# A change to a kernel

A Trainium2 kernel in raw Bass. Each change is traced through the code before it is run; then its result is given, and at the end why.

## The inputs

From the reference program:

~~~python
D_MODEL = 1024
BATCH = 1
SEQ = 256
DEPTH = 2
CHUNK = 64
Q_BLOCK = 128
EPS = 1e-6
SB_HEAD_DIM = 64
SB_WIDTH = D_MODEL // 2
SB_HEADS = SB_WIDTH // SB_HEAD_DIM
CONV_WIDTH = D_MODEL // 2
CONV_KERNEL = 31
EVEN_IN = 3 * SB_WIDTH + 2 * CONV_WIDTH
EVEN_MIX = SB_WIDTH + CONV_WIDTH
DIFF_HEAD_DIM = 64
DIFF_HEADS = D_MODEL // (2 * DIFF_HEAD_DIM)
DIFF_V_DIM = 2 * DIFF_HEAD_DIM
DIFF_QK_WIDTH = DIFF_HEADS * 2 * DIFF_HEAD_DIM
ODD_IN = 2 * DIFF_QK_WIDTH + DIFF_HEADS * DIFF_V_DIM
ODD_MIX = DIFF_HEADS * DIFF_V_DIM
ALIBI_MAX_EXP = 8.0
N_GROUPS = 4
EXPERTS_PER_GROUP = 8
N_EXPERTS = N_GROUPS * EXPERTS_PER_GROUP
TOP_K = 2
D_EXPERT = D_MODEL // 2
MOE_BLOCK = 256
N_EVEN = (DEPTH + 1) // 2
N_ODD = DEPTH // 2
kernel_name = "hybrid_stickbreak_conformer_diffattn_hmoe"
~~~

The reference program's inputs, by name, type and shape:

~~~text
x: float32 [1, 256, 1024]
c: float32 [1, 1024]
w_ada: float32 [2, 1024, 6144]
b_ada: float32 [2, 6144]
mix_norm_g: float32 [2, 1024]
ffn_norm_g: float32 [2, 1024]
even_w_in: float32 [1, 1024, 2560]
conv_b_glu: float32 [1, 1024]
conv_dw: float32 [1, 31, 512]
conv_dw_b: float32 [1, 512]
conv_ln_g: float32 [1, 512]
conv_ln_b: float32 [1, 512]
even_w_out: float32 [1, 1024, 1024]
odd_w_in: float32 [1, 1024, 3072]
qk_norm_q: float32 [1, 64]
qk_norm_k: float32 [1, 64]
lambda_q1: float32 [1, 64]
lambda_k1: float32 [1, 64]
lambda_q2: float32 [1, 64]
lambda_k2: float32 [1, 64]
diff_sub_g: float32 [1, 128]
odd_w_out: float32 [1, 1024, 1024]
moe_w_group: float32 [2, 1024, 4]
moe_b_group: float32 [2, 4]
moe_w_router: float32 [2, 1024, 32]
moe_b_router: float32 [2, 32]
moe_w_gate: float32 [2, 32, 1024, 512]
moe_w_up: float32 [2, 32, 1024, 512]
moe_w_down: float32 [2, 32, 512, 1024]
~~~

## The kernel

This version passes the check below. Parts that the changes do not touch are left out, as marked.

~~~python
import math
from contextlib import ExitStack
import concourse.bass as bass
from concourse import mybir
P = 128
F32 = mybir.dt.float32
BF16 = mybir.dt.bfloat16
I32 = mybir.dt.int32
U32 = mybir.dt.uint32
ALU = mybir.AluOpType
ACT = mybir.ActivationFunctionType
AX = mybir.AxisListType
# ... lines 13 to 16 left out
SIGMOID_FLOOR = -43.0
def build_trunk(nc, x, c, w_ada, b_ada, mix_norm_g, ffn_norm_g, even_w_in, conv_b_glu, conv_dw, conv_dw_b,
# ... lines 19 to 21 left out
    _, S, D = x.shape
    TB = S // P
    KD = D // P
    TAPS, CONV = conv_dw.shape[1:]
    CB = CONV // P
    PAD = TAPS - 1
    HD = 64
    NPAIR = (even_w_in.shape[2] - 2 * CONV) // 3 // P
    NH = D // P
    NG = moe_w_group.shape[2]
    NE, _, F = moe_w_gate.shape[1:]
# ... lines 33 to 36 left out
    EP = NE // WIDE
# ... lines 38 to 42 left out
    HALF = 512
    RING = 4
    ADA_FIRST = 6
    UNROLL = 2
    QUARTER = KD * F // 4
    FIRST_ORDER = (1, 2, 3, 0)
    ctx = ExitStack()
    with ctx:
        def sb(name, shape, dt=F32):
            return ctx.enter_context(nc.sbuf_tensor(name, shape, dt))
        def sem(name):
            return ctx.enter_context(nc.semaphore(name))
        RINGT = sb("weight_ring", [P, RING, 8 * 1024])
        X = sb("x_tokens", [P, TB, D])
        HT = sb("h_or_mix_T", [P, KD, S])
        GATE = sb("gate_rows", [P, 2, D])
        PART = sb("ada_partials", [P, 4, 256])
        SHIFT = sb("shift", [P, 4, KD])
        SCALE = sb("scale", [P, 4, KD])
        GAIN = sb("norm_gain", [P, 4, KD])
        BADA = sb("ada_bias", [P, 12, KD])
        CCOL = sb("cond_cols", [P, 3, KD])
        IDENT = sb("ident", [P, P])
# ... lines 66 to 68 left out
        BEFORE = sb("before", [P, P], BF16)
# ... lines 70 to 75 left out
        CV1 = sb("conv_taps", [P, TAPS * CB])
        CV2 = sb("small_cols", [P, 32])
# ... lines 78 to 82 left out
        STAT = sb("norm_stat", [P, 6])
        OWN = sb("own_column", [P, 32])
# ... lines 85 to 112 left out
        XN = part_of(4096, TB, KD, P)
# ... lines 114 to 116 left out
        CIN = part_of(3072, CB, S + PAD)
        CSQ = part_of(3072, CB, S)
        CACC = part_of(4288, CB, S)
# ... lines 120 to 124 left out
        CROW = part_of(6848, 2, P)
        CREP = part_of(8640, KD, 32)
# ... lines 127 to 137 left out
        PICK = part_of(8960, KD, 32)
# ... lines 139 to 151 left out
        PS = ctx.enter_context(nc.psum_tensor("psum", [P, 8, 512], F32))
        slab_in = [sem(f"slab_in_{i}") for i in range(RING)]
        rest_in = [sem(f"rest_in_{i}") for i in range(RING)]
# ... lines 155 to 157 left out
        norm_in = [sem("norm_in_0"), sem("norm_in_1")]
        router_in = sem("router_in")
        router_packed = sem("router_packed")
        rows_in = sem("rows_in")
        vectors_in = sem("vectors_in")
        gate_bias_in = sem("gate_bias_in")
        pool_step = sem("pool_step")
        consts_ready = sem("consts_ready")
        dve_step = sem("dve_step")
        act_step = sem("act_step")
# ... lines 168 to 173 stand in the diff
        ada_ready = sem("ada_ready")
        rows_turned = sem("rows_turned")
        cols_ready = sem("cols_ready")
        norm_stat = sem("norm_stat")
        xn_ready = sem("xn_ready")
        xn_turned = sem("xn_turned")
        h_dve = sem("h_dve")
        h_act = sem("h_act")
        proj_done = sem("proj_done")
        qkv_out = sem("qkv_out")
        glu_out = sem("glu_out")
# ... lines 185 to 206 left out
        wout_done = sem("wout_done")
# ... lines 208 to 265 left out
        ADA_BANK = (4, 5, 4, 5, 5, 3, 5, 4, 4, 5, 4, 5)
        JOIN_BANK = {2: 4, 5: 4, 8: 4, 11: 5}
        COPIED = (2, 6, 7, 5, 8, 11)
        PART_SLOT = {2: 0, 6: 2, 7: 3, 5: 1, 8: 0, 11: 1}
        ADA_HEAD = ADA_ORDER[:8]
        def sums_by(n):
            return ADA_ORDER.index(n) + 1
        def copies_by(n):
# ... lines 274 to 285 stand in the diff
        GROUP = 6 * UNROLL // RING
        ADDS = 4 * (EP + 1) + 1
        SPOT = ([slab[2] for slab in head_slabs] + list(TURNS[0]) * (6 * EP // RING)
                + [slab[2] for slab in mid_slabs] + list(TURNS[1]) * (6 * EP // RING))
        def place(n):
            return RINGT[:, SPOT[n], :]
        def home(n, half):
            for start in MOE0:
                if start <= n < start + 6 * EP:
                    return (SPOT[n], 0) if half else (SPOT[n - 1] if n > start else TURNS[0][RING - 1], 1)
            return SPOT[n], half
        def region(n, half):
            spot, at = home(n, half)
            return RINGT[:, spot, at * KD * F:(at + 1) * KD * F]
        def filled(n, half):
            spot, at = home(n, half)
            return (slab_in, rest_in)[at][spot]
        def landed(n, half):
            return 16 * sum(home(m, h) == home(n, half) for m in range(n + 1) for h in range(2)
                            if (m, h) <= (n, half) and not (m in MOE0 and h == 0))
        def occupant(n):
            return max(m for m in range(n) if SPOT[m] == SPOT[n])
        def slab_index(kind, arg):
            for n, s in enumerate(head_slabs):
                if s[:2] == (kind, arg):
                    return n
            for n, s in enumerate(mid_slabs):
# ... lines 313 to 324 stand in the diff
        gate_src = moe_w_gate.rearrange("l e (p k) f -> l p e (k f)", k=KD)
        up_src = moe_w_up.rearrange("l e (p k) f -> l p e (k f)", k=KD)
        down_src = moe_w_down.rearrange("l e (p k) n -> l p e (k n)", k=KF)
        def wide(n, cols=1024):
            return place(n)[:, 0:KD * cols].rearrange("p (k n) -> p k n", k=KD)
        def expert_slab(w):
            return RINGT[:, w, 0:KD * F]
# ... lines 332 to 340 left out
        def overflow_loads(sp, L):
            m = more[L]
            sp.wait_ge(count_ready, L + 1)
            count = sp.value_load(CNTI[0:1, 0:1], min_val=0, max_val=S)
            with sp.If(count > SLOT):
                with sp.Fori(0, ROUNDS) as r:
                    with sp.Fori(0, NE) as q:
                        step = r * NE + q
                        sp.wait_ge(down_done, 2 * EP * (L + 1))
                        sp.wait_ge(m["slots"], step * 4 + 4)
                        for w, src in enumerate((gate_src, up_src, down_src)):
                            sp.dma_start(expert_slab(w), src[L, :, bass.ds(q, 1), :].rearrange("p e n -> p (e n)")).then_inc(m["slabs"], 16)
                sp.wait_ge(m["added"], 4 * NE * ROUNDS)
        @block.sync
        def _(sp):
            def load_fixed(n, kind, arg, free=None, rest_free=None):
# ... lines 357 to 367 stand in the diff
                if free is not None:
                    sp.wait_ge(*free)
                sp.dma_start(dst[:, 0:first], src[:, 0:first]).then_inc(slab_in[SPOT[n]], 16)
# ... lines 371 to 376 stand in the diff
                src = (gate_src, up_src, down_src)[k % 6 // 2]
                sp.dma_start(region(n, half).rearrange("p (e n) -> p e n", e=1),
                             src[L, :, bass.ds(quad * WIDE + (k % 2 * 2 + half), 1), :]).then_inc(filled(n, half), 16)
            def load_quarter(L, k, half):
                n = MOE0[L] + k
                at = (2 * (k % 2) + half) * QUARTER
                src, quad = (gate_src, 0) if k < 2 else (down_src, EP - 1)
                first = k + half == 0
                sp.dma_start(by_quarter(EXTRA if first else region(n, half)),
                             src[L, :, quad * WIDE:(quad + 1) * WIDE, at:at + QUARTER]).then_inc(
                    extra_in if first else filled(n, half), 16)
            def load_experts(L):
# ... lines 389 to 393 left out
                for k in range(2):
                    if L == 0:
                        sp.wait_ge(*head_slabs[occupant(MOE0[0] + k)][3:])
                    else:
                        sp.wait_ge(*mid_slabs[occupant(MOE0[1] + k) - MID0][3:])
                    load_first(k, 1)
                    load_first(k + 1, 0)
                sp.wait_ge(*((conv_out, 1), (scores_done, NH))[L])
                load_first(0, 0)
                sp.wait_ge(out_half, L + 1)
                load_first(2, 1)
                for half in ((1, 0), (0, 1))[L]:
                    if half == 0:
                        sp.wait_ge(wout_done, 4 * (L + 1))
                        load_first(3, 0)
                    else:
                        sp.wait_ge(ada_half, L + 1)
                        load_first(3, 1)
                sp.wait_ge(ada_summed, sums_by((5, 11)[L]))
                load_first(4, 0)
                sp.wait_ge(first_quarters, 3 * L + 1)
                load_unit(L, 4, 1, 0)
                for half in range(2):
                    sp.wait_ge(first_quarters, 3 * L + 2 + half)
                    load_unit(L, 5, half, 0)
                def follow(turn, k):
                    sp.wait_ge(*slab_free(k % 6 // 2, turn * UNROLL + (EP * L + k // 6 + 1)))
# ... lines 421 to 424 left out
                with sp.Fori(0, EP // UNROLL - 2) as i:
                    for k in range(6 * UNROLL):
                        follow(i + 1, k)
                for k in range(6 * UNROLL - RING - 2):
                    follow(EP // UNROLL - 1, k)
                for k in range(LAST - RING, LAST + 2 - RING):
                    sp.wait_ge(*slab_free(k % 6 // 2, EP * (L + 1)))
                    for half in range(2):
# ... lines 433 to 450 stand in the diff
                m = occupant(MID0 + n)
                if m >= MID0:
                    frees = (mid_slabs[m - MID0][3:], None)
                else:
                    frees = (((up_done, EP), None), ((up_done, EP), (last_quarters, 1)),
                             ((last_quarters, 2), (last_quarters, 3)), ((down_done, 2 * EP), None))[n]
                load_fixed(MID0 + n, *mid_slabs[n][:2], *frees)
            load_experts(1)
            overflow_loads(sp, 1)
            for u in range(4):
                h, t = divmod(u, 2)
                sp.wait_ge(x_added, 2 * ADDS - 4 + u + 1)
                sp.dma_start(out[0, t * P:(t + 1) * P, h * HALF:(h + 1) * HALF],
                             X[:, t, h * HALF:(h + 1) * HALF]).then_inc(out_stored, 16)
            sp.wait_ge(out_stored, 16 * 4)
        @block.gpsimd
        def _(pool):
            g = nc.gpsimd
            steps = [0]
            def link(ins):
                steps[0] += 1
                ins.then_inc(pool_step, 1)
                pool.wait_ge(pool_step, steps[0])
# ... lines 474 to 509 left out
            def zero_fills(L):
                pool.wait_ge(x_mixed, 4 * L + 1)
                g.memset(YS[:, :], 0.0).then_inc(y_ready, 2)
                pool.wait_ge(ada_summed, sums_by((5, 11)[L]))
                g.memset(SWT[:, :, :, :], 0.0).then_inc(x_added, 1)
            zero_fills(0)
            for h in range(NH):
                if h == 0:
                    pool.wait_ge(qk_out, 16)
                    pool.wait_ge(cols_ready, 4)
# ... lines 520 to 525 left out
        def _(act):
            a = nc.scalar
            steps = [0]
            def link(ins):
                steps[0] += 1
                ins.then_inc(act_step, 1)
                act.wait_ge(act_step, steps[0])
            def load_vectors(pairs, arrived):
# ... lines 534 to 539 stand in the diff
                    (CROW[12:16, 1, :], conv_ln_g[0].rearrange("(b c) -> b c", c=P)),
                    (CROW[16:20, 1, :], conv_ln_b[0].rearrange("(b c) -> b c", c=P)),
                    (CROW[20:21, 1, :], diff_sub_g)]
            rows += [(CROW[r:r + 1, 1, h * HD:(h + 1) * HD], v)
# ... lines 544 to 549 stand in the diff
            def norm_statistics(stage, t):
                if stage:
                    act.wait_ge(x_added, ADDS - 1 + t)
                link(a.activation(XN[:, t, :, :].rearrange("p k q -> p (k q)"), X[:, t, :], ACT.Square,
                                  accum_out=STAT[:, t:t + 1]))
                link(a.activation(STAT[:, 2 + t:3 + t], STAT[:, t:t + 1], ACT.Ln, scale=1.0 / D, bias=EPSC[:, 0:1]))
                a.activation(STAT[:, 2 + t:3 + t], STAT[:, 2 + t:3 + t], ACT.Exp, scale=-0.5).then_inc(norm_stat, 1)
            def halves_statistics():
                for u in range(4):
# ... lines 559 to 564 left out
                    else:
                        link(a.activation(STAT[:, 2 + t:3 + t], STAT[:, t:t + 1], ACT.Ln, scale=1.0, bias=STAT[:, 4 + t:5 + t]))
                        a.activation(STAT[:, 2 + t:3 + t], STAT[:, 2 + t:3 + t], ACT.Exp, scale=-0.5).then_inc(norm_stat, 1)
            def mixed_statistics(L, t):
# ... lines 569 to 575 left out
                a.activation(STAT[:, 2 + t:3 + t], STAT[:, 2 + t:3 + t], ACT.Exp, scale=-0.5).then_inc(norm_stat, 1)
            def take_turned(stage, t):
                act.wait_ge(xn_turned, 4 * stage + 2 * t + 2)
                bank = turned_banks(stage, t)[1]
                a.copy(HT[:, KD // 2:KD, t * P:(t + 1) * P], PS[:, bank, :].rearrange("p (k q) -> p k q", q=P)).then_inc(h_act, 1)
            def modulate(stage, t):
                act.wait_ge(ada_ready, 3 * stage + 2)
                act.wait_ge(xn_turned, 4 * stage + 2 * t + 2)
                bank = turned_banks(stage, t)[1]
# ... lines 585 to 587 left out
                ins.then_inc(h_act, 1)
            def copy_partials(n):
                act.wait_ge(ada_summed, sums_by(n))
                a.copy(PART[:, PART_SLOT[n], :], PS[:, ADA_BANK[n], 0:256]).then_inc(ada_copied, 1)
# ... lines 592 to 609 left out
            def take_projection(u):
                act.wait_ge(proj_done, u + 1)
# ... lines 612 to 622 left out
            act.wait_ge(glu_out, 8)
# ... lines 624 to 637 left out
            def take_heads(i):
                act.wait_ge(pv_done, i + 1)
                a.copy(HT[:, i, :], PS[:, 7, 0:S]).then_inc(heads_out, 1)
# ... lines 641 to 657 left out
            a.activation(CSQ[:, :, :], CACC[:, :, :], ACT.Square).then_inc(conv_squared, 1)
# ... lines 659 to 664 left out
            def moe(L):
                stage = 2 * L + 1
                for t in range(TB):
# ... lines 668 to 670 left out
                    a.activation(XN[:, t, :, :], X[:, t, :].rearrange("p (q k) -> p k q", k=KD), ACT.Identity,
                                 scale=STAT[:, 2 + t:3 + t]).then_inc(xn_ready, 1)
                if L == 0:
                    act.dma_start(GATE[:, 0, :], b_ada[1, 2 * D:3 * D].partition_broadcast(P)).then_inc(gate_bias_in, 16)
# ... lines 675 to 718 left out
            act.dma_start(GATE[:, 1, :], b_ada[1, 5 * D:6 * D].partition_broadcast(P)).then_inc(gate_bias_in, 16)
# ... lines 720 to 731 left out
            for u in range(20):
                if u < 18:
                    act.wait_ge(proj_done, 18 + u + 1)
# ... lines 735 to 745 left out
                if u >= 18:
                    exps(u - 18)
                    act.wait_ge(proj_done, 18 + u + 1)
                if u >= 16:
                    v = u - 16
                    a.copy(Vo[:, v // 2, (v % 2) * HALF:(v % 2 + 1) * HALF], PS[:, 6 + u % 2, :]).then_inc(v_out, 1)
# ... lines 752 to 771 left out
        def _(dve):
            v = nc.vector
            steps = [0]
            def link(ins):
                steps[0] += 1
                ins.then_inc(dve_step, 1)
                dve.wait_ge(dve_step, steps[0])
            dve.wait_ge(cond_in, 16)
            v.tensor_scalar(CCOL[:, 1, :], CCOL[:, 0, :], SIGMOID_FLOOR, None, ALU.max).then_inc(cond_negated, 1)
# ... lines 781 to 784 left out
            v.tensor_copy(CREP[:, :, :], CCOL[:, 1, :].unsqueeze(2).broadcast_to([P, KD, 32])).then_inc(cond_in_place, 1)
            def take_modulation(n):
                L, j = divmod(n, 6)
                st = 2 * L + j // 3
                if j % 3 < 2:
                    if n in COPIED:
                        dve.wait_ge(ada_copied, copies_by(n))
                        sums, picked = PART[:, PART_SLOT[n], :], PART[:, 0, :].rearrange("p (k q) -> p k q", k=KD)
                    else:
                        dve.wait_ge(ada_summed, sums_by(n))
                        sums, picked = PS[:, ADA_BANK[n], 0:256], PICK
                    link(v.tensor_tensor(picked.rearrange("p k q -> p q k"), sums.rearrange("p (q k) -> p q k", k=KD),
                                         OWN[:, :].unsqueeze(2).broadcast_to([P, 32, KD]), ALU.mult))
                    link(v.tensor_reduce((SHIFT, SCALE)[j % 3][:, st, :], picked, AX.X, ALU.add))
                if j in (0, 3):
                    v.tensor_tensor(SHIFT[:, st, :], SHIFT[:, st, :], BADA[:, n, :], ALU.add).then_inc(ada_ready, 1)
                elif j in (1, 4):
                    link(v.tensor_tensor(SCALE[:, st, :], SCALE[:, st, :], BADA[:, n, :], ALU.add))
                    v.scalar_tensor_tensor(out=SCALE[:, st, :], in0=SCALE[:, st, :], scalar=1.0, in1=GAIN[:, st, :],
                                           op0=ALU.add, op1=ALU.mult).then_inc(ada_ready, 1)
                else:
                    dve.wait_ge(ada_joined, n // 3 + 1)
                    row = GATE[:, j // 3, :]
                    if L == 0:
                        dve.wait_ge(vectors_in, 16 * N_VECTORS)
                    else:
                        dve.wait_ge(gate_bias_in, 32)
                    link(v.tensor_tensor(row[:, 0:HALF], PS[:, 6, :], row[:, 0:HALF], ALU.add))
# ... lines 813 to 822 stand in the diff
                    ins = v.tensor_scalar(HT[:, k, t * P:(t + 1) * P], PS[:, bank, k * P:(k + 1) * P], SCALE[:, stage, k:k + 1],
                                          SHIFT[:, stage, k:k + 1], ALU.mult, ALU.add)
                ins.then_inc(h_dve, 1)
            def add_mixed(L, t):
                dve.wait_ge(ada_ready, 9 if L else 3)
                for h in range(2):
                    u = 2 * t + h
                    dve.wait_ge(wout_done, 4 * L + u + 1)
                    y = PS[:, mixed_banks[u], :]
                    link(v.tensor_tensor(y, y, GATE[:, 0, h * HALF:(h + 1) * HALF], ALU.mult))
                    xs = X[:, t, h * HALF:(h + 1) * HALF]
                    v.tensor_tensor(xs, y, xs, ALU.add).then_inc(x_mixed, 1)
            dve.wait_ge(consts_ready, 1)
# ... lines 836 to 860 stand in the diff
                link(v.tensor_tensor(CIN[:, :, PAD:PAD + S], CIN[:, :, PAD:PAD + S], CACC[:, :, :], ALU.mult))
            def conv_taps(lo, hi):
                for j in range(lo, hi):
                    for b in range(CB):
                        src = CIN[:, b, j:j + S]
                        tap = CV1[:, j * CB + b:j * CB + b + 1]
                        if j == 0:
                            ins = v.tensor_scalar(CACC[:, b, :], src, tap, CV2[:, 8 + b:9 + b], ALU.mult, ALU.add)
                        else:
                            dve.wait_ge(conv_done, CB * (j - 1) + b + 1)
                            ins = v.scalar_tensor_tensor(out=CACC[:, b, :], in0=src, scalar=tap, in1=CACC[:, b, :],
# ... lines 872 to 926 left out
            v.memset(NDIST[0:HD, P + 3 * HD:3 * P], NEG).then_inc(cols_ready, 1)
# ... lines 928 to 943 left out
            def moe(L):
                stage = 2 * L + 1
                for t in range(TB):
                    add_mixed(L, t)
                    if t == 0:
                        dve.wait_ge(router_packed, 2)
                        dve.wait_ge(ada_ready, 3 * stage + 2)
# ... lines 951 to 953 left out
                    v.tensor_copy(HT[:, 0:KD // 2, t * P:(t + 1) * P],
                                  PS[:, turned_banks(stage, t)[0], :].rearrange("p (k q) -> p k q", q=P)).then_inc(h_dve, 1)
# ... lines 956 to 1078 left out
                with dve.If(count > SLOT):
                    v.tensor_scalar(RANK[:, :, :], RANK[:, :, :], float(SLOT2 - SLOT), None, ALU.add).then_inc(m["dve"], 1)
                    with dve.Fori(0, ROUNDS) as r:
                        at = r * (per_round + per_one * NE) + 1
                        dve.wait_ge(m["dve"], at)
                        v.tensor_scalar(RANK[:, :, :], RANK[:, :, :], -float(SLOT2), None, ALU.add).then_inc(m["dve"], 1)
                        for n, f in enumerate(slot_positions()):
                            dve.wait_ge(m["dve"], at + n + 1)
                            f().then_inc(m["dve"], 1)
                        dve.wait_ge(m["dve"], at + 7)
                        v.tensor_copy(CNT[:, :], CNT[:, :]).then_inc(m["dve"], 1)
                        with dve.Fori(0, NE) as q:
# ... lines 1091 to 1122 left out
                            for h in range(2):
                                v.tensor_tensor(YS[:, h * HALF:(h + 1) * HALF], PS[:, 6 + h, :],
                                                GATE[:, 1, h * HALF:(h + 1) * HALF], ALU.mult).then_inc(m["dve"], 1)
# ... lines 1126 to 1132 left out
            v.tensor_copy(CREP1[:, :, :], CCOL[:, 1, :].unsqueeze(2).broadcast_to([P, KD, 32])).then_inc(cond_in_place, 1)
# ... lines 1134 to 1140 left out
            for u in range(16):
                dve.wait_ge(qk_rstd, u + 1)
                dst, gain = (QTo, CV2[:, 24:25]) if u < 8 else (KTo, CV2[:, 22:23])
                v.scalar_tensor_tensor(out=dst[:, u % 8, :], in0=PS[:, u % 4, 0:S], scalar=gain, in1=RSo[u % 2][:, :],
                                       op0=ALU.mult, op1=ALU.mult).then_inc(qk_out, 1)
            def biased(h):
# ... lines 1147 to 1150 left out
                for cc in range(2):
                    for t in range(TB):
                        at = slice(t * P, (1 + 2 * t) * P)
# ... lines 1154 to 1164 left out
            for h in range(NH):
# ... lines 1166 to 1171 left out
                for t in range(TB):
                    at = slice(t * P, (1 + 2 * t) * P)
                    ins = v.tensor_scalar(SCo[:, h % 2, 0, at], SCo[:, h % 2, 0, at], st[:, 12 + t:13 + t], None, ALU.mult)
                link(ins)
                for t in range(TB):
                    at = slice(t * P, (1 + 2 * t) * P)
                    v.scalar_tensor_tensor(out=PRo[:, at], in0=SCo[:, h % 2, 1, at], scalar=st[:, 16 + t:17 + t],
                                           in1=SCo[:, h % 2, 0, at], op0=ALU.mult, op1=ALU.add).then_inc(diff_ready, 1)
# ... lines 1180 to 1188 left out
        def _(pe):
            def mm(out_, lhsT, rhs, first, last, **kw):
                return pe.matmul(out_, lhsT, rhs, start=first, stop=last, **kw)
            def keep_warm(bank, n):
                for _ in range(n):
                    mm(PS[:, bank, 0:P], IDENT[:, :], IDENT[:, :], True, True, skip_group_check=True)
            def slab_ready(n):
                pe.wait_ge(slab_in[SPOT[n]], landed(n, 0))
            def rest_ready(n):
                pe.wait_ge(rest_in[SPOT[n]], landed(n, 1))
            def modulation_sums(n, lo=0, hi=KD):
# ... lines 1200 to 1207 stand in the diff
                        pe.wait_ge(ada_ready, {2: 1, 6: 2, 7: 3, 4: 4, 8: 8, 9: 8, 10: 9, 11: 10}[n])
                cond = CREP if n in ADA_HEAD else CREP1
                for k in range(lo, hi):
                    if k == ADA_FIRST:
                        rest_ready(s)
                    for g in range(4):
                        ins = mm(PS[32 * g:32 * g + 32, ADA_BANK[n], 0:256], cond[:, k, :], wide(s)[:, k, 256 * g:256 * g + 256],
                                 k == 0, k == KD - 1, skip_group_check=True)
                if hi == KD:
# ... lines 1217 to 1222 stand in the diff
                    pe.wait_ge(cols_ready, 2)
                for g in range(4):
                    bank, at = (6, JOIN_BANK[n])[g // 2], 256 * (g % 2)
                    ins = mm(PS[:, bank, at:at + 256], IDENT[:, 32 * g:32 * g + 1].broadcast_to([P, P]), PART[:, PART_SLOT[n], :],
                             True, True, skip_group_check=True)
# ... lines 1228 to 1235 stand in the diff
                    src = X[:, t, :].rearrange("p (q k) -> p k q", k=KD)
                else:
                    pe.wait_ge(xn_ready, 2 * stage + t + 1)
                    src = XN[:, t]
                for b, bank in enumerate(turned_banks(stage, t)):
                    for k in range(4):
                        ins = pe.transpose(PS[:, bank, k * P:(k + 1) * P], src[:, 4 * b + k, :], IDENT[:, :])
                    ins.then_inc(xn_turned, 1)
            def h_in_place(stage, blocks):
                pe.wait_ge(h_dve, 2 * stage + blocks)
                pe.wait_ge(h_act, 2 * stage + blocks)
            def project_T(bank, w, cols, first_of=None, tiles=range(KD)):
                for k in tiles:
                    if first_of is not None and k == KD // 2:
                        rest_ready(first_of)
                    ins = mm(PS[:, bank, 0:S], w[:, k, cols:cols + P], HT[:, k, :], k == 0, k == KD - 1,
                             skip_group_check=True)
                return ins
            def project(bank, w, cols, t, first_of=None):
                for k in range(KD):
                    if first_of is not None and k == KD // 2:
                        rest_ready(first_of)
                    ins = mm(PS[:, bank, :], HT[:, k, t * P:(t + 1) * P], w[:, k, cols:cols + HALF], k == 0, k == KD - 1)
                return ins
            mixed = {}
            def mix_out(L, u, blocks):
                t, h = divmod(u, 2)
                slab = slab_index(("even_out", "odd_out")[L], 0)
                if (L, 0) not in mixed:
                    slab_ready(slab)
                    rest_ready(slab)
                    pe.wait_ge(ada_ready, (3, 11)[L])
                done = mixed.setdefault((L, u), set())
                for k in blocks:
                    ins = mm(PS[:, mixed_banks[u], :], HT[:, k, t * P:(t + 1) * P], wide(slab)[:, k, h * HALF:(h + 1) * HALF],
                             not done, len(done) == KD - 1, skip_group_check=True)
                    done.add(k)
                    if u == 3 and k == KD // 2 - 1:
                        ins.then_inc(out_half, 1)
                if len(done) == KD:
                    ins.then_inc(wout_done, 1)
# ... lines 1277 to 1315 stand in the diff
                if u in (9, 12):
                    modulation_sums({9: 2, 12: 6}[u])
            def logits(i):
                if i == 0:
                    pe.wait_ge(qkv_out, 10)
                if i >= 2:
                    pe.wait_ge(logs_min, i - 1)
                for h in range(2):
                    r = slice(h * HD, (h + 1) * HD)
                    b = 2 * (i % 2) + h
                    mm(PS[:, b, 0:S], KTe[r, i, 0:P], QTe[r, i, :], True, True)
# ... lines 1327 to 1336 left out
            def values(i):
# ... lines 1338 to 1340 left out
                for h in range(2):
                    cols = slice(i * P + h * HD, i * P + (h + 1) * HD)
# ... lines 1343 to 1369 left out
            pe.wait_ge(conv_done, TAPS * CB)
            channel_sum(CACC, 0).then_inc(conv_mean, 1)
            values(3)
            pe.wait_ge(ada_ready, 5)
# ... lines 1374 to 1381 left out
            pe.wait_ge(heads_out, NPAIR)
# ... lines 1383 to 1388 left out
            def moe(L):
# ... lines 1390 to 1397 left out
                for t in range(TB):
# ... lines 1399 to 1407 left out
                    for k in range(KD):
                        for e in range(2):
                            at = t * P + e * HD
# ... lines 1411 to 1421 left out
                mm(PS[:, 7, P + NE:P + 2 * NE], ALL[:, :], CHOSEN[:, 0, :], False, True,
                   skip_group_check=True).then_inc(rank_done, 1)
                mm(PS[:, 0, 0:NE], ALL[:, :], CHOSEN[:, 0, :], True, False, skip_group_check=True)
                mm(PS[:, 0, 0:NE], ALL[:, :], CHOSEN[:, 1, :], False, True,
                   skip_group_check=True).then_inc(counted, 1)
# ... lines 1427 to 1445 left out
                def narrow(slabs, later):
                    w = all_in(slabs, later)
                    for h in range(2):
                        for k in range(KF):
                            for e in range(WIDE):
                                ins = mm(PS[e * SLOT:(e + 1) * SLOT, 6 + h, :], HIDT[:, k, e * SLOT:(e + 1) * SLOT],
                                         w[e][:, k * D + h * HALF:k * D + (h + 1) * HALF], k == 0, k == KF - 1,
                                         skip_group_check=True)
# ... lines 1454 to 1456 left out
                def widen_first(slabs, xt, taken):
                    parts = quarters(slabs)
                    parts[0] = (extra_in, 16 * (L + 1), by_quarter(EXTRA))
                    for n, part in enumerate(FIRST_ORDER):
# ... lines 1461 to 1463 left out
                        for k in (2 * part, 2 * part + 1):
                            for e in range(WIDE):
                                ins = mm(PS[e * SLOT:(e + 1) * SLOT, 0, :], xt[:, k, e * SLOT:(e + 1) * SLOT],
                                         w[:, e, k % 2 * F:(k % 2 + 1) * F], n == 0 and k % 2 == 0, n == 3 and k % 2 == 1,
                                         skip_group_check=True)
# ... lines 1469 to 1605 left out
            for u in range(20):
# ... lines 1607 to 1613 left out
                first_of = s if u in (8, 16) else None
# ... lines 1615 to 1635 left out
            for h in range(NH):
# ... lines 1637 to 1658 left out
                mm(PS[:, 3, P:S], Vo[:, 1, h * P:(h + 1) * P], PTo[:, S:S + P], False, True,
                   skip_group_check=True).then_inc(o_done, 1)
# ... lines 1661 to 1691 left out
~~~

## The check

Each version is built for the chip and then run in the instruction-level simulator with its race detector on. The run must end, and the outputs must be finite and agree with the reference within bounds. A version can fail by a data race, a semaphore race, a deadlock, NaN or inf, wrong values, a read of memory that it has not written, or a refusal by the build. The simulator fills memory that was never written with NaN and refuses most reads of bytes that still belong to an earlier tile. The race detector takes semaphore waits and drains, with what follows from them, as order. Queue order serves between TensorE's matmuls and transposes, except in the row-tile case below; on another engine it does not order a compute instruction's write after an earlier compute instruction's read, whatever the distance. It also counts as data races, when nothing orders them, two engines on one PSUM bank and 32-partition quadrant, reads included; two matmuls from different row tiles of one tiling mode into one bank and quadrant; and two Pool instructions in which different Q7 cores both read or both write the same 16 partitions, the cores being counted from each operand's start partition. A wait on an engine's compute instruction covers its earlier compute instructions. Most reads of SBUF or PSUM bytes last written under another tensor's name are refused, padding included.

## Change 1, to the kernel above

~~~diff
--- before.py
+++ after.py
@@ -168,6 +168,7 @@
         cond_exp = sem("cond_exp")
         cond_in_place = sem("cond_in_place")
         cond_negated = sem("cond_negated")
+        half_summed = sem("half_summed")
         ada_summed = sem("ada_summed")
         ada_copied = sem("ada_copied")
         ada_joined = sem("ada_joined")
@@ -274,12 +275,14 @@
             return COPIED.index(n) + 1
         def ada(n, at):
             return ("ada", n, at, ada_summed, sums_by(n))
-        head_slabs = [ada(0, 0), ada(1, 1), ("even_in", 1, 2, proj_done, 10), ("even_in", 2, 3, proj_done, 8),
-                      ("even_in", 0, 0, proj_done, 18), ada(2, 1), ada(6, 3), ada(3, 2),
-                      ada(7, 1), ada(4, 3), ("even_out", 0, 0, wout_done, 4), ada(5, 2)]
-        mid_slabs = [("odd_in", 0, 1, proj_done, 26), ("odd_in", 1, 3, proj_done, 34), ("odd_in", 2, 0, proj_done, 38),
-                     ada(8, 2), ada(9, 1), ada(10, 3), ("odd_out", 0, 0, wout_done, 8), ada(11, 2)]
-        TURNS = [(1, 3, 0, 2), (1, 3, 0, 2)]
+        head_slabs = [ada(0, 0), ada(1, 1), ("even_in", 0, 2, proj_done, 8), ("even_in", 1, 3, proj_done, 10),
+                      ("even_in", 2, 0, proj_done, 18), ada(2, 1), ada(6, 2), ada(3, 3),
+                      ada(7, 1), ada(4, 2), ("even_out", 0, 0, wout_done, 4), ada(5, 3)]
+        mid_slabs = [("odd_in", 0, 1, proj_done, 26), ("odd_in", 1, 2, proj_done, 34), ("odd_in", 2, 0, proj_done, 38),
+                     ada(8, 3), ada(9, 1), ada(10, 2), ("odd_out", 0, 0, wout_done, 8), ada(11, 3)]
+        TURNS = [(1, 2, 0, 3), (1, 2, 0, 3)]
+        ATTN = NPAIR * P
+        EVEN_COLS = (slice(3 * ATTN, 3 * ATTN + 2 * CONV), slice(2 * ATTN, 3 * ATTN), slice(0, 2 * ATTN))
         MOE0 = [len(head_slabs), len(head_slabs) + 6 * EP + len(mid_slabs)]
         MID0 = MOE0[0] + 6 * EP
         assert (6 * UNROLL) % RING == 0 and EP % UNROLL == 0
@@ -313,12 +316,14 @@
                 if s[:2] == (kind, arg):
                     return MID0 + n
         def turned_banks(stage, t):
+            if stage == 0:
+                return ((0, 6), (2, 7))[t]
             if (stage, t) == (1, 0):
                 return 2, 7
             return (0, 1) if (t == 0) == (stage == 0) else (2, 3)
         mixed_banks = (4, 5, 0, 1)
         ada_src = w_ada.rearrange("l (p k) n -> l p k n", k=KD)
-        even_in_src = even_w_in[0].rearrange("(p k) n -> p k n", k=KD)
+        even_in_src = even_w_in[0].rearrange("(h p k) n -> h p k n", h=2, k=KD // 2)
         odd_in_src = odd_w_in[0].rearrange("(p k) n -> p k n", k=KD)
         out_srcs = {"even_out": even_w_out[0].rearrange("(k p) n -> p k n", p=P),
                     "odd_out": odd_w_out[0].rearrange("(k p) n -> p k n", p=P)}
@@ -357,11 +362,8 @@
                 if kind == "ada":
                     src = ada_src[arg // 6, :, :, (arg % 6) * D:(arg % 6 + 1) * D]
                     dst = wide(n)
-                elif kind in ("even_in", "odd_in"):
-                    src = (even_in_src if kind == "even_in" else odd_in_src)
-                    cols = min(1024, src.shape[2] - 1024 * arg)
-                    src = src[:, :, 1024 * arg:1024 * arg + cols]
-                    dst = wide(n, cols)
+                elif kind == "odd_in":
+                    src, dst = odd_in_src[:, :, 1024 * arg:1024 * (arg + 1)], wide(n)
                 else:
                     src, dst = out_srcs[kind], wide(n)
                 first = ADA_FIRST if kind == "ada" else KD // 2
@@ -371,6 +373,16 @@
                 if rest_free is not None:
                     sp.wait_ge(*rest_free)
                 sp.dma_start(dst[:, first:KD], src[:, first:KD]).then_inc(rest_in[SPOT[n]], 16)
+            def load_half(n, half):
+                kind, arg = head_slabs[n][:2]
+                if kind == "ada":
+                    cols = slice(half * HALF, (half + 1) * HALF)
+                    src, dst = ada_src[0, :, :, arg * D + cols.start:arg * D + cols.stop], wide(n)[:, :, cols]
+                else:
+                    cols = EVEN_COLS[arg]
+                    src = even_in_src[half, :, :, cols]
+                    dst = wide(n, cols.stop - cols.start)[:, half * KD // 2:(half + 1) * KD // 2]
+                sp.dma_start(dst, src).then_inc((slab_in, rest_in)[half][SPOT[n]], 16)
             LAST = 6 * EP - 2
             def load_unit(L, k, half, quad):
                 n = MOE0[L] + k
@@ -433,18 +445,22 @@
                         load_quarter(L, k + RING, half)
             sp.dma_start(CCOL[:, 0, :], c.rearrange("o (p k) -> p (o k)", k=KD)).then_inc(cond_in, 16)
             sp.dma_start(X[:, :, :], x[0].rearrange("(t p) d -> p t d", p=P)).then_inc(x_in, 16)
-            load_fixed(0, *head_slabs[0][:2])
+            for half in range(2):
+                for n in range(3):
+                    load_half(n, half)
             with nc.allow_non_contiguous_dma(reason="small vectors"):
-                for n in range(1, len(head_slabs)):
+                for n in range(3, len(head_slabs)):
                     if n >= RING:
                         sp.wait_ge(*head_slabs[occupant(n)][3:])
-                    load_fixed(n, *head_slabs[n][:2])
-                    if n in (1, 4):
-                        L = n // 4
-                        norms = norm_in[L]
-                        sp.dma_start(BADA[:, 6 * L:6 * L + 6, :], b_ada[L].rearrange("(j p k) -> p j k", p=P, k=KD)).then_inc(norms, 16)
-                        sp.dma_start(GAIN[:, 2 * L, :], mix_norm_g[L].rearrange("(p k) -> p k", k=KD)).then_inc(norms, 16)
-                        sp.dma_start(GAIN[:, 2 * L + 1, :], ffn_norm_g[L].rearrange("(p k) -> p k", k=KD)).then_inc(norms, 16)
+                    if n < 5:
+                        for half in range(2):
+                            load_half(n, half)
+                    else:
+                        load_fixed(n, *head_slabs[n][:2])
+                    if n == 4:
+                        sp.dma_start(BADA[:, 6:12, :], b_ada[1].rearrange("(j p k) -> p j k", p=P, k=KD)).then_inc(norm_in[1], 16)
+                        sp.dma_start(GAIN[:, 2, :], mix_norm_g[1].rearrange("(p k) -> p k", k=KD)).then_inc(norm_in[1], 16)
+                        sp.dma_start(GAIN[:, 3, :], ffn_norm_g[1].rearrange("(p k) -> p k", k=KD)).then_inc(norm_in[1], 16)
             load_experts(0)
             overflow_loads(sp, 0)
             for n in range(len(mid_slabs)):
@@ -534,6 +550,13 @@
                 with nc.allow_non_contiguous_dma(reason="small vectors"):
                     for dst, src in pairs:
                         act.dma_start(dst, src).then_inc(arrived, 16)
+            def in_halves(cols):
+                return cols.rearrange("(a p k) -> p a k", p=P, k=KD // 2)
+            norms = [(BADA[:, 0:2, :].rearrange("p j (h k) -> p (j h) k", h=2), in_halves(b_ada[0, 0:2 * D])),
+                     (GAIN[:, 0, :].rearrange("p (h k) -> p h k", h=2), in_halves(mix_norm_g[0]))]
+            tail_norms = [(BADA[:, 3:5, :], b_ada[0, 3 * D:5 * D].rearrange("(j p k) -> p j k", p=P, k=KD)),
+                          (GAIN[:, 1, :], ffn_norm_g[0].rearrange("(p k) -> p k", k=KD))]
+            load_vectors(norms, norm_in[0])
             rows = [(CROW[0:TAPS * CB, 0, :], conv_dw[0].rearrange("t (b c) -> (t b) c", c=P)),
                     (CROW[0:8, 1, :], conv_b_glu[0].rearrange("(b c) -> b c", c=P)),
                     (CROW[8:12, 1, :], conv_dw_b[0].rearrange("(b c) -> b c", c=P)),
@@ -544,6 +567,7 @@
                      for r, v in ((21, qk_norm_q), (22, qk_norm_k)) for h in range(2)]
             assert len(rows) == N_ROWS
             load_vectors(rows, rows_in)
+            load_vectors(tail_norms, norm_in[0])
             a.preload_act_table_set("natural_log_exp_and_others")
             act.wait_ge(cond_negated, 1)
             a.activation(CCOL[:, 1, :], CCOL[:, 1, :], ACT.Exp, scale=-1.0).then_inc(cond_exp, 1)
@@ -813,10 +837,34 @@
                     v.tensor_tensor(row[:, HALF:D], PS[:, JOIN_BANK[n], :], row[:, HALF:D], ALU.add).then_inc(ada_ready, 1)
             def normalise(stage, t):
                 dve.wait_ge(norm_stat, 2 * stage + t + 1)
-                v.tensor_scalar(XN[:, t, :, :], X[:, t, :].rearrange("p (q k) -> p k q", k=KD),
-                                STAT[:, 2 + t:3 + t], None, ALU.mult).then_inc(xn_ready, 1)
+                if stage:
+                    src, dst = X[:, t, :].rearrange("p (q k) -> p k q", k=KD), XN[:, t, :, :]
+                else:
+                    src = X[:, t, :].rearrange("p (h q k) -> p h k q", h=2, k=KD // 2)
+                    dst = XN[:, t, :, :].rearrange("p (h k) q -> p h k q", h=2)
+                v.tensor_scalar(dst, src, STAT[:, 2 + t:3 + t], None, ALU.mult).then_inc(xn_ready, 1)
+            def take_half(n, half):
+                if half:
+                    dve.wait_ge(ada_summed, sums_by(n))
+                else:
+                    dve.wait_ge(half_summed, n + 1)
+                ks = slice(half * KD // 2, (half + 1) * KD // 2)
+                picked, dst = PICK[:, 0:KD // 2, :], (SHIFT, SCALE)[n][:, 0, ks]
+                link(v.tensor_tensor(picked.rearrange("p k q -> p q k"),
+                                     PS[:, ADA_BANK[n], half * P:(half + 1) * P].rearrange("p (q k) -> p q k", k=KD // 2),
+                                     OWN[:, :].unsqueeze(2).broadcast_to([P, 32, KD // 2]), ALU.mult))
+                link(v.tensor_reduce(dst, picked, AX.X, ALU.add))
+                ins = v.tensor_tensor(dst, dst, BADA[:, n, ks], ALU.add)
+                if n:
+                    link(ins)
+                    ins = v.scalar_tensor_tensor(out=dst, in0=dst, scalar=1.0, in1=GAIN[:, 0, ks], op0=ALU.add, op1=ALU.mult)
+                if half:
+                    ins.then_inc(ada_ready, 1)
+                else:
+                    link(ins)
             def modulate(stage, t):
-                dve.wait_ge(ada_ready, 3 * stage + 2)
+                if stage:
+                    dve.wait_ge(ada_ready, 3 * stage + 2)
                 dve.wait_ge(xn_turned, 4 * stage + 2 * t + 1)
                 bank = turned_banks(stage, t)[0]
                 for k in range(KD // 2):
@@ -836,25 +884,27 @@
             v.tensor_reduce(OWN[:, :], IDENT[:, :].rearrange("p (g q) -> p q g", g=4), AX.X, ALU.add)
             for t in range(TB):
                 normalise(0, t)
-            dve.wait_ge(norm_in[0], 16 * 3)
-            take_modulation(0)
-            dve.wait_ge(rows_turned, 2)
-            v.tensor_copy(CV1[:, :], PS[:, 6, 0:TAPS * CB]).then_inc(cols_ready, 1)
-            v.tensor_copy(CV2[:, 0:23], PS[:, 6, P:P + 23]).then_inc(cols_ready, 1)
-            take_modulation(1)
+            dve.wait_ge(norm_in[0], 16 * 4)
+            for n in range(2):
+                take_half(n, 0)
             for t in range(TB):
                 modulate(0, t)
+            dve.wait_ge(rows_turned, 2)
+            v.tensor_copy(CV1[:, :], PS[:, 4, S:S + TAPS * CB]).then_inc(cols_ready, 1)
+            v.tensor_copy(CV2[:, 0:23], PS[:, 4, S + P:S + P + 23]).then_inc(cols_ready, 1)
+            for n in range(2):
+                take_half(n, 1)
             dve.wait_ge(cols_ready, 2)
             v.tensor_scalar(CV2[:, 23:24], CV2[:, 20:21], 1.0 - LAM0, None, ALU.mult)
             v.tensor_scalar(CV2[:, 24:25], CV2[:, 21:22], QSCALE, None, ALU.mult).then_inc(cols_ready, 1)
             link(v.memset(CIN[:, :, 0:PAD], 0.0))
             for b in range(CB):
                 dve.wait_ge(proj_done, b + 1)
-                v.tensor_scalar(CIN[:, b, PAD:PAD + S], PS[:, b % 4, 0:S], CV2[:, b:b + 1], None,
+                v.tensor_scalar(CIN[:, b, PAD:PAD + S], PS[:, b, 0:S], CV2[:, b:b + 1], None,
                                 ALU.add).then_inc(glu_out, 1)
             for b in range(CB):
                 dve.wait_ge(proj_done, CB + b + 1)
-                v.tensor_scalar(CACC[:, b, :], PS[:, (CB + b) % 4, 0:S], CV2[:, 4 + b:5 + b], SIGMOID_FLOOR,
+                v.tensor_scalar(CACC[:, b, :], PS[:, b, S:2 * S], CV2[:, 4 + b:5 + b], SIGMOID_FLOOR,
                                 ALU.add, ALU.max).then_inc(glu_out, 1)
             def glu():
                 dve.wait_ge(glu_exp, 1)
@@ -1200,8 +1250,8 @@
                 s = slab_index("ada", n)
                 if lo == 0:
                     slab_ready(s)
-                    if n in (0, 8):
-                        pe.wait_ge(cond_in_place, 1 + n // 8)
+                    if n == 8:
+                        pe.wait_ge(cond_in_place, 2)
                     if n in (3, 5):
                         pe.wait_ge(ada_copied, copies_by({3: 6, 5: 7}[n]))
                     elif n > 1:
@@ -1217,6 +1267,19 @@
                     ins.then_inc(ada_summed, 1)
                 elif hi == KD // 2:
                     ins.then_inc(ada_half, 1)
+            def half_sums(n, half):
+                if half:
+                    rest_ready(n)
+                else:
+                    slab_ready(n)
+                    if n == 0:
+                        pe.wait_ge(cond_in_place, 1)
+                for k in range(KD):
+                    for g in range(4):
+                        at = half * HALF + g * P
+                        ins = mm(PS[32 * g:32 * g + 32, ADA_BANK[n], half * P:(half + 1) * P], CREP[:, k, :],
+                                 wide(n)[:, k, at:at + P], k == 0, k == KD - 1, skip_group_check=True)
+                ins.then_inc(ada_summed if half else half_summed, 1)
             def gate_join(n):
                 pe.wait_ge(ada_copied, copies_by(n))
                 if n == 2:
@@ -1228,8 +1291,8 @@
                 ins.then_inc(ada_joined, 1)
             def small_columns():
                 pe.wait_ge(rows_in, 16 * N_ROWS)
-                pe.transpose(PS[:, 6, 0:TAPS * CB], CROW[0:TAPS * CB, 0, :], IDENT[0:TAPS * CB, 0:TAPS * CB]).then_inc(rows_turned, 1)
-                pe.transpose(PS[:, 6, P:P + 23], CROW[0:23, 1, :], IDENT[0:23, 0:23]).then_inc(rows_turned, 1)
+                pe.transpose(PS[:, 4, S:S + TAPS * CB], CROW[0:TAPS * CB, 0, :], IDENT[0:TAPS * CB, 0:TAPS * CB]).then_inc(rows_turned, 1)
+                pe.transpose(PS[:, 4, S + P:S + P + 23], CROW[0:23, 1, :], IDENT[0:23, 0:23]).then_inc(rows_turned, 1)
             def turn_xn(stage, t):
                 if stage % 2:
                     pe.wait_ge(x_mixed, 4 * (stage // 2) + 2 * t + 2)
@@ -1277,39 +1340,42 @@
             pe.wait_ge(consts_ready, 1)
             for t in range(TB):
                 turn_xn(0, t)
-            modulation_sums(0)
+            half_sums(0, 0)
+            keep_warm(1, 8)
+            half_sums(1, 0)
             small_columns()
-            keep_warm(7, 12)
-            modulation_sums(1)
-            keep_warm(7, 16)
-            s = slab_index("even_in", 1)
-            slab_ready(s)
-            for half in range(2):
-                if half == 1:
-                    rest_ready(s)
-                for u in range(CB):
-                    for tokens in (slice(0, P), slice(P, S)) if u == 0 and half == 0 else (slice(0, S),):
-                        if half == 0:
-                            h_in_place(0, tokens.stop // P)
+            keep_warm(3, 4)
+            glu = slab_index("even_in", 0)
+            def project_glu(units, half):
+                for u in units:
+                    bank, at = u % CB, u // CB * S
+                    for tokens in (slice(0, P), slice(P, S)) if u == 0 else (slice(0, S),):
+                        pe.wait_ge((h_dve, h_act)[half], tokens.stop // P)
                         for k in range(half * KD // 2, (half + 1) * KD // 2):
-                            ins = mm(PS[:, u, tokens], wide(s)[:, k, HALF + u * P:HALF + (u + 1) * P], HT[:, k, tokens],
-                                     k == 0 and tokens.start == 0, k == KD - 1, skip_group_check=True)
+                            ins = mm(PS[:, bank, at + tokens.start:at + tokens.stop], wide(glu)[:, k, u * P:(u + 1) * P],
+                                     HT[:, k, tokens], k == 0 and at + tokens.start == 0, k == KD - 1, skip_group_check=True)
                     if half == 1:
                         ins.then_inc(proj_done, 1)
-            for u in range(CB, 18):
-                s = slab_index("even_in", 1 if u in (8, 9) else 2 if u < 8 else 0)
-                if u in (4, 10):
+            slab_ready(glu)
+            project_glu(range(CB), 0)
+            half_sums(0, 1)
+            project_glu((CB,), 0)
+            half_sums(1, 1)
+            project_glu(range(CB + 1, 2 * CB), 0)
+            rest_ready(glu)
+            project_glu(range(2 * CB), 1)
+            for u in range(8, 18):
+                s = slab_index("even_in", 1 if u < 10 else 2)
+                if u in (8, 10):
                     slab_ready(s)
                 w = u - 4
                 if w < 8:
                     pe.wait_ge(glu_out, w + 1)
                 else:
                     pe.wait_ge(qkv_out, w - 7)
-                first_of = s if u in (4, 10) else None
-                if u < 8:
-                    ins = project_T(u % 4, wide(s, CONV), (u - 4) * P, first_of)
-                elif u < 10:
-                    ins = project(u % 4, wide(s), 0, u - 8)
+                first_of = s if u in (8, 10) else None
+                if u < 10:
+                    ins = project(u % 4, wide(s, ATTN), 0, u - 8, first_of)
                 else:
                     ins = project_T(u % 4, wide(s), (u - 10) * P, first_of)
                 ins.then_inc(proj_done, 1)
~~~

### Trace

**1. The hunks in order.**
- A semaphore `half_summed` is added.
- Head slabs are reordered: GLU columns in slot 2, V in slot 3, QK in slot 0. `TURNS` and `EVEN_COLS` follow.
- `turned_banks(0, t)` becomes (0, 6), (2, 7). `even_in_src` is split in halves of 512 input rows.
- `load_fixed` loses its `even_in` branch, and `load_half` is added.
- SP loads slabs 0 to 2 half by half, then 3 and 4. The layer-0 norm vectors move to the ACT queue (`norm_in[0]`, four DMAs).
- DVE: `normalise` gets a split layout; `take_half` reads `ADA_BANK[n]`; `modulate` loses its stage-0 wait; the CV1/CV2 copies read bank 4; the GLU reads use banks 0 to 3, at columns 0:S and S:2S.
- PE: `half_sums`, `small_columns` in bank 4, `project_glu`, new order and waits.

**2. Do the loads and their counts agree?** `load_half` increments `slab_in` for half 0 and `rest_in` for half 1, by 16 each. `landed(n, half)` counts one per slab and half, so slabs 0 to 4 match. Slab 4 (slot 0) waits on `occupant(4)` = 0, that is `ada_summed` ≥ 1, after both halves of ada(0) are consumed. Slab 3 is the first use of slot 3. `EVEN_COLS` with ATTN = 512 gives 1536:2560 (GLU, 1024 wide), 1024:1536 (V, 512) and 0:1024 (QK). `wide(s, ATTN)` matches the 512-wide V slab. This closes.

**3. Are the norm vectors right?** `in_halves(b_ada[0, 0:2 * D])` has 2048 elements: a = 4, p = 128, k = 4. The destination `(j h) k` is 4 × 4, with strides that merge. Two DMAs in `norms` and two in `tail_norms` make 64, which `dve.wait_ge(norm_in[0], 16 * 4)` awaits in full. Entries 2 and 5 of BADA are not loaded for layer 0, but those are gate rows, which `take_modulation` adds from GATE. This closes.

**4. Does the split layout agree?** For stage 0, `normalise` places feature h·512 + q·4 + k at block 4h + k, row q. `even_in_src` has (h p k), the same map. `half_sums` takes columns half·512 + g·128, which hold 32 q by 4 k for group g; `take_half` picks q by OWN and sums. The four ks of that half receive the result. The DVE operands have at most three free dimensions. Values agree.

**5. Bank 4 at the beginning.** ADA_BANK is (4, 5, ...), so n = 0 uses bank 4 and n = 1 bank 5. PE issues:
`half_sums(0, 0)` into bank 4, columns 0:128, then `half_summed` = 1;
`keep_warm(1, 8)`;
`half_sums(1, 0)` into bank 5, `half_summed` = 2;
`small_columns()`, whose transposes write `PS[:, 4, S:S + TAPS * CB]` and `PS[:, 4, S + P:S + P + 23]`.
DVE, after `dve.wait_ge(half_summed, n + 1)` with n = 0, reads `PS[:, ADA_BANK[n], half * P:(half + 1) * P]`, bank 4 columns 0:128, on all four quadrants.

Does anything put that read before the transposes? PE's waits in between are `slab_ready(1)`, a DMA count, and `pe.wait_ge(rows_in, 16 * N_ROWS)`, another DMA count raised by ACT-queue loads. Neither comes from DVE. Could the transposes instead precede the read? The read waits on `half_summed` 1 and `norm_in[0]` 64; `rows_turned` is awaited only after both `modulate` calls. So neither order is forced. The columns are disjoint, but the Trainium skill's PSUM page says TensorE writes and VectorE reads in one bank and quadrant collide whatever the address, and the check counts that as a data race. The suspicion stands.

**6. Bank 4 a second time.** DVE copies CV1 and CV2 from bank 4 after `modulate(0, 1)`. PE reaches `half_sums(0, 1)`, writing bank 4 columns 128:256, after `project_glu(range(CB), 0)`, which waits only on `h_dve` ≥ 2. That covers the two `modulate` calls, not the copies behind them. `cols_ready` is awaited by PE only in `gate_join(2)`, later. A second unordered pair.

**7. Banks 0 to 3 in the GLU.** `project_glu(range(2 * CB), 1)` runs u = 0 to 7 with `bank, at = u % CB, u // CB * S`.
- u = 0 writes bank 0 columns 0:256 and raises `proj_done` to 1.
- u = 4 writes bank 0 columns 256:512. Its waits are `pe.wait_ge((h_dve, h_act)[half], tokens.stop // P)`, satisfied already.
- DVE, on `dve.wait_ge(proj_done, b + 1)` with b = 0, reads `PS[:, b, 0:S]`, bank 0.

Before the change, units from CB onward waited on `glu_out` w + 1; now that wait starts at u = 8. Nothing orders the DVE read against u = 4. The same holds for u = 5, 6, 7 in banks 1, 2, 3. A third place of the same kind.

**8. Accumulation bits in those banks.** Only `k == 0 and at + tokens.start == 0` starts a bank. For u = 0 the first token half clears the bank's bits; the second half finds its columns clear and overwrites; u = 4 does so at columns 256:512. Units 1 to 3 start their own banks before 5 to 7 use them. Sums are right. Reuse of banks 0 and 2 after the transposes is covered: `h_dve` 1 orders the read of bank 0, and `h_dve` 2 is awaited before u = 1 and u = 2. Banks 6 and 7 are read by ACT and not written by the GLU.

**9. Could it hang first?** DVE's `take_half(n, 0)` needs sums that PE issues before any DVE result beyond `xn_ready` and `cond_in_place`. PE's first `h_dve` wait is met by `modulate`, which awaits the half sums and the turned blocks. `take_half(n, 1)` awaits `ada_summed`, which PE raises without needing ACT. ACT's stage-0 `modulate` then needs `ada_ready` 2, raised by `take_half(1, 1)`, and PE's half 1 awaits `h_act`. No cycle in the printed lines.

**10. Weighing.** Layouts, counts and progress close. Three places with unordered PSUM bank pairs remain. The earliest is the `small_columns` transposes into bank 4 against the DVE read in `take_half(0, 0)`; the GLU pairs follow and are equally unprotected. No semaphore fault or build refusal shows ahead of them. The forecast is a data race through a PSUM bank conflict.

Verdict before the run: it fails with a data race (chance of passing: 4 in 100).

### Result

The version failed with a data race.

~~~text
PsumBankConflict: PSUM bank conflict (core 0): DVE READ(psum) and the earlier PE WRITE(psum) both use PSUM bank 4, partitions 0-31, and nothing orders them: the earlier instruction is PE instruction #89 and engine DVE is only synchronized with PE instructions through #48.
Prior Instruction I-3116 :  PE Matmult wait:S[rows_in]>=160 out=[dt.float32@psum_set+2304:[[4096, 128], [1, 124]]] in=[dt.float32@ident_set:[[128, 124], [1, 124]], dt.float32@phase_region_set+6848:[[9984, 124], [1, 128]]] start_tensor_calc=True stop_tensor_calc=True is_transpose=True tile_size=(128, 128) tile_position=(0, 0)  update:S[rows_turned]++1
Current Instruction I-1468 : DVE TensorTensor wait:S[half_summed]>=1 out=[dt.float32@phase_region_set+8960:[[9984, 128], [1, 32], [32, 4]]] in=[dt.float32@psum_set+2048:[[4096, 128], [1, 128]], dt.float32@own_column_set:[[32, 128], [1, 32], [0, 4]]] op=AluOpType.mult  update:S[dve_step]++1
~~~

## Trying a fix

Step 5 found this pair: PE #89, the `small_columns` transpose raising `rows_turned`, writes bank 4 unordered with DVE's `half_summed` read (I-1468), synchronized through PE #48 only. Bank 3, copied before `modulate`, separates them and cures step 6; later GLU reads cure step 7.

~~~diff
--- before.py
+++ after.py
@@ -888,9 +888,9 @@
             for n in range(2):
                 take_half(n, 0)
+            dve.wait_ge(rows_turned, 2)
+            v.tensor_copy(CV1[:, :], PS[:, 3, S:S + TAPS * CB]).then_inc(cols_ready, 1)
+            v.tensor_copy(CV2[:, 0:23], PS[:, 3, S + P:S + P + 23]).then_inc(cols_ready, 1)
             for t in range(TB):
                 modulate(0, t)
-            dve.wait_ge(rows_turned, 2)
-            v.tensor_copy(CV1[:, :], PS[:, 4, S:S + TAPS * CB]).then_inc(cols_ready, 1)
-            v.tensor_copy(CV2[:, 0:23], PS[:, 4, S + P:S + P + 23]).then_inc(cols_ready, 1)
             for n in range(2):
                 take_half(n, 1)
@@ -900,5 +900,5 @@
             link(v.memset(CIN[:, :, 0:PAD], 0.0))
             for b in range(CB):
-                dve.wait_ge(proj_done, b + 1)
+                dve.wait_ge(proj_done, CB + b + 1)
                 v.tensor_scalar(CIN[:, b, PAD:PAD + S], PS[:, b, 0:S], CV2[:, b:b + 1], None,
                                 ALU.add).then_inc(glu_out, 1)
@@ -1292,6 +1292,6 @@
             def small_columns():
                 pe.wait_ge(rows_in, 16 * N_ROWS)
-                pe.transpose(PS[:, 4, S:S + TAPS * CB], CROW[0:TAPS * CB, 0, :], IDENT[0:TAPS * CB, 0:TAPS * CB]).then_inc(rows_turned, 1)
-                pe.transpose(PS[:, 4, S + P:S + P + 23], CROW[0:23, 1, :], IDENT[0:23, 0:23]).then_inc(rows_turned, 1)
+                pe.transpose(PS[:, 3, S:S + TAPS * CB], CROW[0:TAPS * CB, 0, :], IDENT[0:TAPS * CB, 0:TAPS * CB]).then_inc(rows_turned, 1)
+                pe.transpose(PS[:, 3, S + P:S + P + 23], CROW[0:23, 1, :], IDENT[0:23, 0:23]).then_inc(rows_turned, 1)
             def turn_xn(stage, t):
                 if stage % 2:
@@ -1345,5 +1345,5 @@
             half_sums(1, 0)
             small_columns()
-            keep_warm(3, 4)
+            keep_warm(1, 4)
             glu = slab_index("even_in", 0)
             def project_glu(units, half):
~~~

`h_dve` now covers the bank 3 copies before any GLU matmul, and bank 4 holds only sums. Each GLU read waits for both units of its bank; `glu_out` 5 to 8 guards reuse from unit 8. PE raises `rows_turned` and units 4 to 7 without needing the delayed DVE work, so no cycle appears. The remaining risk is a second fault hidden in left-out lines, such as another PSUM reader or a changed slot. Chance of passing: 83 in 100.

The patched version passed the check.

The run confirms that the patched version is free of bank conflicts in the simulator; it was not run on a chip. It cures the fault, though no hunk was tested alone. One forecast clause is false: units 4 to 7 do need delayed DVE work, since `h_dve` comes from `modulate`, now behind the copies. Given up are `modulate` ahead of `rows_turned` and early GLU reads; by the code, PE waits on `glu_out` before units 4 to 7 of the half 1 pass would allow the early reads again. `rows_turned` needs none of the delayed work, because PE raises it before its first `h_dve` wait, so the forecast of no cycle stands.

## Why change 1 failed

The check and the Trainium skill's PSUM page count bank and quadrant, so disjoint columns do not separate a TensorE write from a VectorE read. Before the change `small_columns` wrote bank 6, which the DVE read of ada(0) in bank 4 never met. That page measures such an overlap on trn2 as `PSUM_COLLISION`, with mostly wrong data for the reader, so a chip run would be harmed when the two coincide.

The trace in hindsight. Step 5 decided it and names the reported pair. Step 9 is false in one clause: "`ada_summed`, which PE raises without needing ACT". PE first needs `rows_in`, raised by ACT-queue loads, and `xn_ready`, which follows ACT's `norm_stat`; those come before ACT's `ada_ready` wait, so the finding of no cycle stands. Steps 6 and 7 are real by the code, though the message names neither. The patched version has neither: the copies in bank 3 precede `modulate`, so `h_dve` covers them, and each first GLU read waits for `proj_done` ≥ CB + b + 1, when both units of its bank are done. Its pass also supports steps 2 to 4, 8 and the no-hang finding in the simulator.

To carry over. When a change moves a PSUM scratch output to another bank or packs two outputs into one bank, list every other engine's access to that bank and quadrant, and find a wait or a drain, or a chain of them, that orders each pair even if the columns are disjoint.
